# A change to a kernel

A Trainium2 kernel in Tile. Each change is traced through the code before it is run; then its result is given, and at the end why.

## The inputs

From the reference program:

~~~python
D_MODEL = 1024
BATCH = 1
SEQ = 512
DEPTH = 2
CHUNK = 64
N_MIXERS = 2
POOL_WINDOWS = (2, 4, 8, 16)
POOL_GROUPS = len(POOL_WINDOWS)
POOL_GW = D_MODEL // POOL_GROUPS
N_HEADS = 16
HEAD_DIM = D_MODEL // N_HEADS
LEFT_CHUNKS = 8
BAND_CHUNKS = LEFT_CHUNKS + 1
BAND = BAND_CHUNKS * CHUNK
REL_CLIP = 256
D_FF = 2816
CONV_W = 3
N_A = (DEPTH + 1) // 2
N_B = DEPTH // 2
EPS = 1e-6
kernel_name = "hybrid_pool_chunkattn_convffn"
_drawn_inputs = setup_inputs
def setup_inputs(seed: int = 0) -> dict:
    key = jax.random.key(seed)
    ks = jax.random.split(key, 16)
    f32 = jnp.float32
    D, F = D_MODEL, D_FF
    nrm = lambda k, shape, s: jax.random.normal(k, shape, f32) * s
    return {
        "x": nrm(ks[0], (BATCH, SEQ, D), 1.0),
        "mix_norm": 1.0 + nrm(ks[1], (DEPTH, D), 0.02),
        "ffn_norm": 1.0 + nrm(ks[2], (DEPTH, D), 0.02),
        "pool_w": nrm(ks[3], (N_A, POOL_GROUPS, POOL_GW, POOL_GW), POOL_GW ** -0.5),
        "pool_b": nrm(ks[4], (N_A, D), 0.02),
        "pool_scale": 1.0 + nrm(ks[5], (N_A, D), 0.1),
        "attn_wqkv": nrm(ks[6], (N_B, D, 3 * D), D ** -0.5),
        "attn_q_norm": 1.0 + nrm(ks[7], (N_B, HEAD_DIM), 0.02),
        "attn_k_norm": 1.0 + nrm(ks[8], (N_B, HEAD_DIM), 0.02),
        "attn_rel_bias": nrm(ks[9], (N_B, N_HEADS, 2 * REL_CLIP + 1), 0.1),
        "attn_wo": nrm(ks[10], (N_B, D, D), D ** -0.5),
        "ffn_w_gate": nrm(ks[11], (DEPTH, D, F), D ** -0.5),
        "ffn_w_val": nrm(ks[12], (DEPTH, D, F), D ** -0.5),
        "ffn_conv_w": nrm(ks[13], (DEPTH, CONV_W, F), CONV_W ** -0.5),
        "ffn_conv_b": nrm(ks[14], (DEPTH, F), 0.02),
        "ffn_w_out": nrm(ks[15], (DEPTH, F, D), F ** -0.5),
    }
def setup_inputs(seed=0):
    import zlib
    import numpy as np
    out = dict(_drawn_inputs(seed))
    spreads = {}
    factors = {'mix_norm': 3.529,
     'ffn_norm': 3.197,
     'pool_b': 2.811,
     'attn_q_norm': 8.0,
     'attn_k_norm': 8.0,
     'attn_rel_bias': 6.862,
     'ffn_conv_b': 4.829}
    for name, (base, spread) in spreads.items():
        noise = np.random.default_rng([zlib.crc32(name.encode()), seed]).standard_normal(out[name].shape)
        drawn = base * np.exp(spread * noise) if base else spread * noise
        out[name] = __import__('jax').numpy.asarray(drawn.astype(out[name].dtype))
    for name, factor in factors.items():
        out[name] = (out[name] * factor).astype(out[name].dtype)
    return out
~~~

## The kernel

This version passes the check below. Parts that the changes do not touch are left out, as marked.

~~~python
from contextlib import ExitStack, nullcontext
import concourse.bass as bass
import concourse.tile as tile
from concourse import mybir
from concourse._compat import with_exitstack
from concourse.masks import make_identity
F32 = mybir.dt.float32
F32R = mybir.dt.float32r
AF = mybir.ActivationFunctionType
OP = mybir.AluOpType
PSUM = bass.MemoryType.PSUM
P = 128
S = 512
D = 1024
KD = D // P
F = 2816
NF = F // P
H = 16
HD = 64
NPAIR = H // 2
TT = S // P
WINDOWS = (2, 4, 8, 16)
PADW = 16
BANDW = P + PADW
EPS = 1e-6
CLIP = 256
RLEN = 639
NEG = -1e30
HALF = S // 2
LINE, CONST = 512, 128
# ... lines 31 to 39 stand in the diff
PLACES = ("o.x1 q.c5 f.s2 o.x2 f.s3 o.x3 f.b11", "f.a1 f.h2 f.s4 o.l4 q.c6 n.load o.b22", "o.a3 f.h3 f.l2 o.a4 f.b21", "o.c0 f.a2 f.l3 f.a5 o.t4",
          "n.h1 f.h4 o.c1 o.v3 o.c2 o.v4 f.t2", "f.v1 o.c3 n.l1 f.v2 f.t3", "n.s1 o.c4 f.t1")
OUT = ((0, 5), (5, 6), (11, 6), (17, 5))
GM = 6
WAIT, HOLD = (0, 2, 4, 4), 3
C_MIXN = (0, 8)
C_FFNN = (16, 24)
C_PB, C_PS = 32, 40
C_CW = (48, 48 + 4 * NF)
C_QN = 48 + 8 * NF
C_KN = C_QN + 1
NCOL = C_KN + 1
@with_exitstack
def trunk(ctx: ExitStack, tc: tile.TileContext, xt, xT, cols, band, edge, poolw, gv, wout, wqk, wv, wo, rel, out):
    nc = tc.nc
    consts = ctx.enter_context(tc.tile_pool(name="consts", bufs=1))
    wp = ctx.enter_context(tc.tile_pool(name="wp", bufs=3))
    act = ctx.enter_context(tc.tile_pool(name="act", bufs=1))
    tmp = ctx.enter_context(tc.tile_pool(name="tmp", bufs=1))
    dram = ctx.enter_context(tc.tile_pool(name="dram", bufs=1, space=bass.MemoryType.DRAM))
    ps = ctx.enter_context(tc.tile_pool(name="ps", bufs=1, space=PSUM))
    X = [act.tile([P, S], F32, name=f"X{k}") for k in range(KD)]
    set1 = [act.tile([P, S], F32R, name=f"one{k}") for k in range(2 * KD)]
    two = [act.tile([P, 2 * S], F32R, name=f"two{k}") for k in range(KD)]
    set2 = [two[k // 2][:, k % 2 * S:(k % 2 + 1) * S] for k in range(2 * KD)]
    def psum(tag, name, bufs=2):
        return ps.tile([P, S], F32, name=name, tag=tag, bufs=bufs)
    tmp.tile([P, 32], F32, name="fill1")
    def g_tile(name):
        return tmp.tile([P, S], F32, name=name, tag="g", bufs=6)
    def split(raw, hi, lo, eng=None, eng_hi=None):
        if eng_hi:
            eng_hi.tensor_copy(hi, raw)
        else:
            nc.scalar.activation(hi, raw, AF.Copy)
        return (eng or nc.vector).tensor_sub(lo, raw, hi.bitcast(F32))
    def split_scaled(src, scale, hi, lo):
        nc.scalar.activation(hi, src, AF.Copy, scale=scale)
        nc.vector.scalar_tensor_tensor(lo, src, scale, hi.bitcast(F32), op0=OP.mult, op1=OP.subtract)
    def load_split(src, n, name, pool=None, eng=None, tag=(None, None), eng_hi=None):
        raw = wp.tile([P, 1024], F32, name=f"{name}_r", tag="wr")
        if pool:
            hi, lo = (pool.tile([P, n], F32R, name=f"{name}_{c}", tag=t, bufs=2 if t == "as" else 1) for c, t in zip("hl", tag))
        else:
            hi, lo = (wp.tile([P, 1024], F32R, name=f"{name}_{c}", tag=f"w{c}", bufs=2) for c in "hl")
        nc.sync.dma_start(raw[:, :n] if len(src.shape) == 2 else raw.rearrange("p (a b) -> p a b", a=src.shape[1]), src)
        split(raw[:, :n], hi[:, :n], lo[:, :n], eng, eng_hi)
        return hi, lo
    def mm3(o, sh, sl, mh, ml, first, last, **how):
        yield nc.tensor.matmul(o, sh, mh, start=first, stop=False, **how)
        yield nc.tensor.matmul(o, sh, ml, start=False, stop=False, **how)
        yield nc.tensor.matmul(o, sl, mh, start=False, stop=last, **how)
    def run(steps):
        step = None
        for step in steps:
            pass
        return step
    def rsqrt(a, y, t):
        nc.scalar.activation(t, a, AF.Ln)
        seed = nc.scalar.activation(y, t, AF.Exp, scale=-0.5)
        nc.vector.scalar_tensor_tensor(t, y, -0.5, y, op0=OP.mult, op1=OP.mult)
        nc.vector.tensor_mul(t, t, a)
        return seed, nc.vector.scalar_tensor_tensor(y, t, 1.5, y, op0=OP.add, op1=OP.mult)
    def small(name, n, tag="nw"):
        return tmp.tile([P, n], F32, name=name, tag=f"{tag}{n}", bufs=4)
    def sumsq(k, acc, name):
        sq = g_tile(f"{name}_sq{k}") if k else acc
        nc.scalar.activation(sq, X[k], AF.Square)
        if k:
            nc.gpsimd.tensor_add(acc, acc, sq)
    def frame_rstd(acc, name, then=None):
# ... lines 111 to 113 left out
        a, y, t_ = (small(f"{name}_{c}", TT) for c in "ayt")
        nc.vector.tensor_scalar(a, st[:, :TT], 1.0 / D, EPS, op0=OP.mult, op1=OP.add)
        if then:
            then()
        return y, *rsqrt(a, y, t_)
    def on_all(y, name, then=None):
        rb = psum("S", f"{name}_rb", 4)
        for t in range(TT):
            nc.tensor.transpose(rb[:, t * P:(t + 1) * P], y[:, t:t + 1].to_broadcast([P, P]), ident)
# ... lines 123 to 129 left out
    def mixer(sp):
        nc.scalar.preload_act_table_set("natural_log_exp_and_others")
        XT = [sp.tile([P, D], F32, name=f"xt{t}") for t in range(TT)]
# ... lines 133 to 135 left out
        rs = sp.tile([H, RLEN], F32, name="rs")
# ... lines 137 to 144 left out
        raws = [wp.tile([P, 1024], F32, name=f"gv0_0_{i}_r", tag="wr") for i in range(2)]
        for i in range(2):
            nc.sync.dma_start(raws[i], gv[0, 0, i])
        for k in range(KD):
            nc.sync.dma_start(X[k], xT[:, k, :])
# ... lines 150 to 163 left out
        a, y, t_ = (small(f"n0_{c}", TT) for c in "ayt")
        junk = [sp.tile([P, D], mybir.dt.bfloat16, name=f"junk{t}") for t in range(TT)]
        def squares(t, on_act, c=slice(0, D), at=None):
            o = ss[:, t:t + 1] if at is None else ss[:, at:at + 1]
            if on_act:
                nc.scalar.activation(junk[t][:, c], XT[t][:, c], AF.Square, scale=D ** -0.5, accum_out=o)
            else:
                nc.vector.tensor_tensor_reduce(out=junk[t][:, c], in0=XT[t][:, c], in1=XT[t][:, c], scale=1.0 / D, scalar=0.0,
                                               op0=OP.mult, op1=OP.add, accum_out=o)
        def hi(t, c=slice(0, D)):
            nc.scalar.activation(two[t][:, c], XT[t][:, c], AF.Copy, scale=y[:, t:t + 1])
        def lo(t):
            nc.vector.scalar_tensor_tensor(two[TT + t], XT[t], y[:, t:t + 1], two[t].bitcast(F32), op0=OP.mult, op1=OP.subtract)
        def eps(c):
            nc.vector.tensor_scalar(a[:, c], ss[:, c], EPS, None, op0=OP.add)
# ... lines 179 to 181 left out
        nc.vector.scalar_tensor_tensor(a[:, 0:1], ss[:, 0:1], EPS, ss[:, TT:TT + 1], op0=OP.add, op1=OP.add)
        nc.vector.tensor_copy(bd0[:, :, :BANDW], bd)
        rsqrt(a[:, 0:1], y[:, 0:1], t_[:, 0:1])
        nc.scalar.activation(bdr[:, :, P:P + BANDW], bd, AF.Copy)
# ... lines 186 to 193 left out
        rsqrt(a[:, 1:2], y[:, 1:2], t_[:, 1:2])
# ... lines 195 to 199 left out
        rsqrt(a[:, 2:TT], y[:, 2:TT], t_[:, 2:TT])
        pw = [sp.tile([P, 4 * S], F32R, name=f"pw{c}") for c in "hl"]
        zs = [slice(z * 1024, (z + 1) * 1024) for z in range(2)]
        nc.scalar.activation(pw[0][:, zs[0]], pwr[:, zs[0]], AF.Copy)
# ... lines 204 to 209 left out
        nc.scalar.activation(pw[0][:, zs[1]], pwr[:, zs[1]], AF.Copy)
        bs = consts.tile([P, KD], F32, name="bs")
        nc.vector.tensor_mul(bs, col[:, C_PB:C_PB + KD], col[:, C_PS:C_PS + KD])
        for k in range(4):
            nc.gpsimd.tensor_add(X[k], X[k], bs[:, k:k + 1].to_broadcast([P, S]))
        def bias(k):
            nc.scalar.activation(X[k], X[k], AF.Identity, bias=bs[:, k:k + 1])
# ... lines 217 to 244 left out
        def square(k):
            if k:
                sq.append(g_tile(f"f0_sq{k}"))
            nc.scalar.activation(sq[k], X[k], AF.Square)
            if 0 < k < 4:
                nc.gpsimd.tensor_add(acc, acc, sq[k])
        def parts_of(k):
            split_scaled(X[k], col[:, C_FFNN[0] + k:C_FFNN[0] + k + 1], set1[k], set1[KD + k])
        second = [(two[2 + 4 * i], two[3 + 4 * i]) for i in range(2)]
        for k in range(KD):
# ... lines 255 to 257 left out
            for c in range(2):
                s = slice(j * P, (j + 1) * P)
                run(mm3(o_, hi[:, c, s], lo[:, c, s], set1[2 * g + c], set1[KD + 2 * g + c], c == 0, c == 1))
            nc.vector.scalar_tensor_tensor(X[k], o_, col[:, C_PS + k:C_PS + k + 1], X[k], op0=OP.mult, op1=OP.add)
            if k in (1, 2):
                split(raws[k - 1], *first[k - 1])
# ... lines 264 to 267 left out
            if k == KD - 1:
                nc.scalar.activation(second[0][0], XT[0], AF.Copy)
# ... lines 270 to 273 left out
        nc.scalar.activation(second[1][0], XT[1], AF.Copy)
# ... lines 275 to 279 left out
        nc.gpsimd.tensor_scalar(rs[:, :384], rs[:, :384], -1.0, None, op0=OP.mult)
        nc.gpsimd.tensor_copy(rs[:, 384:], rs[:, 383:384].to_broadcast([H, RLEN - 384]))
        nc.gpsimd.dma_start(rdram, rs)
        nc.gpsimd.tensor_scalar(gq[:, 0:1], col[:, C_QN:C_QN + 1], -0.125, None, op0=OP.mult)
# ... lines 284 to 290 left out
    rdram = dram.tile([H, RLEN], F32, name="rdram")
    ET = mybir.EngineType
    with tc.tile_pool(name="start", bufs=1) as sp, tc.manual_schedule(engines={ET.PE, ET.DVE, ET.Activation, ET.Pool, ET.SP}):
        first, second, acc0 = mixer(sp)
    def prepare(XS, c, name):
        acc = g_tile(f"{name}_acc")
        for k in range(KD):
            split_scaled(X[k], col[:, c + k:c + k + 1], XS[k], XS[KD + k])
# ... lines 299 to 301 left out
    def ffn(l, first, pool, acc, summed=None):
# ... lines 303 to 316 left out
        def parts(raw, n, name, out_=False, later=False):
            if out_:
                hi, lo = (out_tile(f"{name}_{c}", c) for c in "hl")
            elif next(ring) == "w":
                hi, lo = (wp.tile([P, 1024], F32R, name=f"{name}_{c}", tag=f"w{c}", bufs=2) for c in "hl")
            else:
                hi, lo = (pool.tile([P, 1024], F32R, name=f"{name}_{c}", tag=f"b{c}", bufs=1) for c in "hl")
            if later:
                nc.scalar.activation(hi[:, :n], raw[:, :n], AF.Copy)
                return hi, lo, lambda: nc.vector.tensor_sub(lo[:, :n], raw[:, :n], hi[:, :n].bitcast(F32))
            split(raw[:, :n], hi[:, :n], lo[:, :n])
            return hi, lo
        def weights(f, i):
            return parts(raw_tile(f"gv{l}_{f}_{i}", gv[l, f, i]), 1024, f"gv{l}_{f}_{i}")
        def hidden(f, a, finish):
# ... lines 332 to 335 left out
            for j in range(1, 3):
                nc.vector.scalar_tensor_tensor(c[:, j:], a[:, :S - j], cw[2 - j], c[:, j:], op0=OP.mult, op1=OP.add)
# ... lines 338 to 345 left out
            nc.scalar.activation(slot[f][0], c, AF.Copy)
            yield
            nc.vector.tensor_sub(slot[f][1], c, slot[f][0].bitcast(F32))
        def early():
            o, w, at = {}, {}, 0
            n = KIND.count("u")
            units = [(f, k, i) for f in range(n) for k in range(KD) for i in range(2)]
            units[2 * KD:] = [(1, k, i) for i in range(2) for k in range(KD)]
            for at, (f, k, i) in enumerate(units):
                if f not in w:
                    if f == 1 and l == 0:
                        w[f] = second
                    else:
                        w[f] = []
                        for j in range(2):
                            with tc.issue_after((known if j else summed).ins) if f else nullcontext():
                                w[f].append(weights(f, j) if f else first[j])
# ... lines 363 to 366 left out
                if at == (19, 14)[l]:
                    order = tc.manual_schedule(engines={ET.DVE, ET.Activation}) if l == 0 else nullcontext()
                    order.__enter__()
                    then = (None, None)
                    if l == 0:
                        third = [parts(raw_tile(f"gv{l}_2_{i}", gv[l, 2, i]), 1024, f"gv{l}_2_{i}", later=True) for i in range(2)]
                        ready[2] = [(hi, lo) for hi, lo, _ in third]
# ... lines 374 to 376 left out
                if at == (22, 18)[l]:
# ... lines 378 to 380 left out
                    order.__exit__(None, None, None)
                hi, lo = w[f][i]
                s = slice(k * P, (k + 1) * P)
                run(mm3(o[f, i], hi[:, s], lo[:, s], set1[k], set1[KD + k], k == 0, k == KD - 1))
            for f in range(n):
# ... lines 386 to 391 left out
                run(hidden(f, a, finish))
            return h, seed, known, made
        B, ready = {}, {}
        def blocks(R):
            h = [x[:, z * S:(z + 1) * S] for x in (sum_tile("ha"), sum_tile("hb")) for z in range(2)]
            h += [out_tile(f"h{c}{z}", c).bitcast(F32)[:, :S] for z in range(2) for c in "hl"]
            with tc.high_priority(), tc.manual_schedule(engines={mybir.EngineType.DVE}):
                for k in range(KD + 2):
                    if k < KD:
                        nc.vector.scalar_tensor_tensor(h[k], X[k], col[:, C_FFNN[l] + k:C_FFNN[l] + k + 1], R, op0=OP.mult, op1=OP.mult)
# ... lines 402 to 414 left out
        def whole(raw, i, j, names):
            made = split(raw, *(slots[c][4 * i + j] for c in range(2)))
# ... lines 417 to 419 left out
        def plain(f):
            o = []
            for i in range(2):
                with ExitStack() as after:
# ... lines 424 to 426 left out
                    hi, lo = ready[f][i] if f in ready else weights(f, i)
                o.append(psum("S", f"gv{l}_{f}_{i}", 4))
                for k in range(KD):
                    s = slice(k * P, (k + 1) * P)
                    mm = run(mm3(o[i], hi[:, s], lo[:, s], *(slots[c][4 * (k % 4) + k // 4] for c in range(2)), k == 0, k == KD - 1))
                    if k % 2 and k < KD - 1:
                        yield mm
                if i == 0:
                    yield mm
            run(hidden(f, o[0], lambda c: nc.vector.tensor_mul(c, o[1], c)))
            yield mm
        def apart(f):
# ... lines 439 to 445 left out
            def product(hl, z, name):
                hi, lo = hl
                tag = next(banks)
                o = psum(tag, f"st{l}_{f}_{name}", 4 if tag == "S" else 2)[:, :HALF]
                cs = [slice((4 * z + i) * P, (4 * z + i + 1) * P) for i in range(4)]
                for i, c in enumerate(cs):
                    run(mm3(o, hi[:, c], lo[:, c], B[i, name][:, 0], B[i, name][:, 1], i == 0, i == 3))
                return o
# ... lines 454 to 457 left out
            w = parts(g, 1024, f"g1_{f}")
            nc.scalar.activation(x1, product(w, 0, "b11"), AF.Copy)
            yield
            nc.vector.tensor_add(a[:, :HALF], x1, product(w, 1, "b21"))
            yield
            w = parts(sa, 1024, f"g2_{f}")
            nc.scalar.activation(x5, product(w, 0, "t1"), AF.Copy)
            yield
            nc.vector.tensor_add(y6, x1, product(w, 1, "t2"))
            nc.vector.tensor_add(y5, y6, x5)
            yield
            w = parts(sb, 1024, f"g3_{f}")
            nc.vector.tensor_add(a[:, HALF:], y5, product(w, 0, "b22"))
            yield
            o = product(w, 1, "t3")[:, None, :].to_broadcast([P, 2, HALF])
            nc.vector.tensor_add(val.rearrange("p (h s) -> p h s", h=2), y.rearrange("p (h s) -> p h s", h=2), o)
            w = parts(a22, 512, f"g4_{f}")
            yield
            nc.vector.tensor_add(val[:, :HALF], val[:, :HALF], product(w, 0, "t4"))
            run(hidden(f, a, lambda c: nc.vector.tensor_mul(c, val, c)))
            yield
        def strassen(f):
# ... lines 480 to 485 left out
            def product(o, hl, z, name, first):
                hi, lo = hl
                cs = [slice((4 * z + i) * P, (4 * z + i + 1) * P) for i in range(4)]
                how = {"skip_group_check": not first}
                if not wide:
                    for i, c in enumerate(cs):
                        run(mm3(o[:, 0], hi[:, c], lo[:, c], B[i, name][:, 0], B[i, name][:, 1], first and i == 0, i == 3, **how))
                    return
                for i, c in enumerate(cs):
                    nc.tensor.matmul(o, hi[:, c], B[i, name], start=first and i == 0, stop=False, **how)
                for i, c in enumerate(cs):
                    nc.tensor.matmul(o[:, 0], lo[:, c], B[i, name][:, 0], start=False, stop=i == 3, **how)
            def flat(o):
                return o.rearrange("p c n -> p (c n)")
            def copy(x, o):
                if wide:
                    nc.scalar.activation(x, flat(o), AF.Copy)
                else:
                    nc.scalar.activation(x[:, :HALF], o[:, 0], AF.Copy)
            def add(x, o):
                if wide:
                    nc.vector.tensor_add(x, x, flat(o))
                else:
                    nc.vector.tensor_add(x[:, :HALF], x[:, :HALF], o[:, 0])
# ... lines 510 to 513 left out
            def load():
                nonlocal raws
                raws = [raw_tile(f"gv{l}_{f}_{i}", gv[l, f, i]) for i in range(2)]
            @step
            def h1():
                nonlocal w1
                w1 = parts(raws[0], 1024, f"g1_{f}", later=True)
# ... lines 521 to 524 left out
            def s1():
                nonlocal sa, sb
                sa, sb = (sum_tile(f"s{x}{f}") for x in "ab")
                nc.vector.tensor_add(sb[:, :S], raws[1][:, :S], raws[1][:, S:])
            @step
            def s2():
                nc.vector.tensor_sub(sa[:, :S], sb[:, :S], raws[0][:, :S])
            @step
            def s3():
                nc.vector.tensor_sub(sa[:, S:], raws[0][:, :S], raws[1][:, :S])
            @step
            def b11():
                nonlocal main
                main = bank("S", "m")
                product(main, w1[:2], 0, "b11", True)
            @step
            def a1():
                nonlocal a
# ... lines 543 to 545 left out
            def s4():
                nc.vector.tensor_sub(sb[:, S:], raws[0][:, S:], sa[:, :S])
            @step
            def h2():
                nonlocal w2
                w2 = parts(sa, 1024, f"g2_{f}", later=True)
# ... lines 552 to 555 left out
            def h3():
                nonlocal w3
                w3 = parts(sb, 1024, f"g3_{f}", later=True)
# ... lines 559 to 562 left out
            def b21():
                nonlocal side
                side = bank("P", "b")
                product(side, w1[:2], 1, "b21", True)
            @step
            def a2():
                add(a, side)
# ... lines 570 to 573 left out
            def t2():
                product(main, w2[:2], 0, "t2", False)
            @step
            def h4():
                nonlocal w4
                w4 = [tmp.tile([P, S], F32R, name=f"g4_{f}_{c}", tag="g", bufs=6) for c in "hl"]
                nc.scalar.activation(w4[0], raws[1][:, S:], AF.Copy)
            @step
            def l4():
                nc.vector.tensor_sub(w4[1], raws[1][:, S:], w4[0].bitcast(F32))
            @step
            def v1():
                nonlocal val
# ... lines 587 to 592 left out
            def t3():
                nonlocal side
                side = bank("S", "t")
                product(side, w2[:2], 1, "t3", True)
            @step
            def t1():
                product(main, w3[:2], 0, "t1", False)
            @step
            def x1():
                nonlocal x
# ... lines 603 to 605 left out
            def x2():
                add(x, side)
# ... lines 608 to 611 left out
            def b22():
                product(main, w3[:2], 1, "b22", False)
            @step
            def a3():
                nc.scalar.activation(a[:, HALF:], main[:, 0], AF.Copy)
# ... lines 617 to 621 left out
            def t4():
                product(side, w4, 0, "t4", False)
# ... lines 624 to 631 left out
            def c0():
                nonlocal gate
# ... lines 634 to 637 left out
            t["c6"] = lambda: run(gate)
            raws = w1 = w2 = w3 = w4 = sa = sb = main = side = a = val = x = gate = None
# ... lines 640 to 644 left out
        def output(g):
# ... lines 646 to 648 left out
            def halves(d):
                w.append(parts(asked.pop((g, d)), m * P, f"ow{l}_{g}_{d}", True, True))
# ... lines 651 to 658 left out
            for d in range(KD):
# ... lines 660 to 662 left out
                for i in range(m):
# ... lines 664 to 670 left out
                    yield from mm3(o, w[d][0][:, s], w[d][1][:, s], *slot[b + i], i == 0, i == m - 1)
                for fs in (slice(0, S),) if l == 0 or g < len(OUT) - 1 or d < KD - 1 else (slice(0, HALF), slice(HALF, S)):
                    nc.vector.tensor_add(X[d][:, fs], o[:, fs], X[d][:, fs])
                    if l == 1 and g == len(OUT) - 1:
                        nc.sync.dma_start(out[d * P:(d + 1) * P, fs], X[d][:, fs])
        def tour():
# ... lines 677 to 681 left out
            def place(f, k):
                for word in PLACES[k].split():
                    x, name = word.split(".")
                    step = steps_of(f + "qofn".index(x) - 2).get(name)
                    if step:
                        step()
            for f in range(KIND.index("s"), NF + 2):
                if f == KIND.index("s"):
                    for g in range(f):
                        if KIND[g] == "p":
                            yield from plain(g)
# ... lines 693 to 698 left out
                for k in range(7):
                    if (f, k) == (ORDERED, 0):
                        order.enter_context(tc.manual_schedule(engines={ET.DVE, ET.Activation, ET.SP}))
                    place(f, k)
                    if steps_of(f - 1 if k in (1, 3) else f):
                        yield
                    if (f, k) == (NF, 3):
                        order.close()
        with tc.manual_schedule(engines={mybir.EngineType.PE}):
            h, seed, known, made = early()
            queue, left, n = [], 0, 0
            order = ExitStack()
# ... lines 711 to 718 left out
            ends = [seq.index((b + m - 1, True)) + 1 for b, m in OUT]
            steps = tour()
            for g, (b, m) in enumerate(OUT):
                points = ends[g] - (ends[g - 1] if g else 0)
                hold = HOLD * 3 * OUT[g - 1][1] if g == len(OUT) - 1 else 0
                todo = left
                for at in range(1, points + 1):
# ... lines 726 to 733 left out
                    if at > wait:
                        due = (todo - hold) * (at - wait) // (points - wait)
                        while todo - left < due:
                            next(queue[0])
                            left -= 1
                if g == len(OUT) - 1:
                    run(steps)
                if g:
                    run(queue.pop(0))
                queue.append(output(g))
                next(queue[0])
                left = KD * 3 * m
            next(queue[0])
            run(queue.pop(0))
    def attention():
        XS = set2
        acc = prepare(XS, C_MIXN[1], "n1")
        O2 = {}
# ... lines 752 to 760 left out
        def products(ov, w, name, eng=None, evict=None):
            for kk in range(4):
                hi, lo = load_split(w[kk], 1024, f"{name}_{kk}", eng=eng)
                for c, t in [(c, t) for c in range(2) for t in range(TT)] if kk < 3 else [(c, t) for t in range(TT) for c in range(2)]:
# ... lines 765 to 767 left out
                    yield from mm3(ov[t], XS[k][:, q], XS[KD + k][:, q], hi[:, s], lo[:, s], k == 0, k == KD - 1)
                    if kk == 3 and c and evict:
                        evict(t)
        def project(c, banks="PQ"):
            nonlocal rcol
            ov = [psum(banks[t // 2], f"qk{c}_{t}", BANKS[banks]) for t in range(TT)]
            ss, a, y, t_ = (big.tile([P, 8 * TT], F32, name=f"qk{c}_{v}", tag="nw", bufs=4) for v in "sayt")
            s3, a3, y3 = (v.rearrange("p (t h) -> p t h", t=TT) for v in (ss, a, y))
            def squares(t):
                sq = g_tile(f"zs{c}_{t}")
                nc.scalar.activation(sq, Z[c, t].rearrange("p h d -> p (h d)"), AF.Square)
                nc.vector.tensor_reduce(s3[:, t, :], sq.rearrange("p (h d) -> p h d", d=HD), axis=mybir.AxisListType.X, op=OP.add)
            def evict(t):
# ... lines 781 to 784 left out
                else:
                    nc.scalar.activation(flat, ov[t], AF.Copy)
                late.append(lambda: squares(t))
            yield from products(ov, wqk[c], f"wqk{c}", nc.gpsimd if c else None, evict)
            if c == 0:
                rcol = frame_rstd(acc, "n1")[0]
                nc.vector.scalar_tensor_tensor(r2, rcol, 1.0 / HD, rcol, op0=OP.mult, op1=OP.mult)
            def norms():
                nc.vector.tensor_mul(a3, s3, r2[:, :, None].to_broadcast([P, TT, 8]))
                nc.vector.tensor_scalar(a, a, EPS, None, op0=OP.add)
                rsqrt(a, y, t_)
                nc.vector.tensor_mul(y3, y3, rcol[:, :, None].to_broadcast([P, TT, 8]))
                for t in range(TT):
                    nc.gpsimd.tensor_mul(Z[c, t], Z[c, t], y3[:, t, :, None].to_broadcast([P, 8, HD]))
            late.append(norms)
        def values(half, banks):
            ov = [psum(banks[t // 2], f"v{half}_{t}", BANKS[banks]) for t in range(TT)]
            def evict(t):
                for hh in range(2):
                    V[t, 2 * half + hh] = vt = set1[(t * 2 + half) * 2 + hh].rearrange("p (h a d) -> p h a d", h=4, a=2)
                    v4 = ov[t][:, hh * 256:(hh + 1) * 256].rearrange("p (h d) -> p h d", d=HD)
                    for e in range(2):
                        split_scaled(v4[:, e::2, :], rcol[:, t:t + 1], vt[:, e::2, e, :], vt[:, e::2, 1 - e, :])
            yield from products(ov, wv[half], f"wv{half}", evict=evict)
        def last_output(after):
            for d in range(KD):
                hi, lo = w[18 + d // 4]
                o = psum("PQ"[d % 2], f"wo{d}_6")
                for p in (6, 7):
                    s = slice((d % 4 * 2 + p - 6) * P, (d % 4 * 2 + p - 5) * P)
                    yield from mm3(o, hi[:, s], lo[:, s], XS[p], XS[KD + p], p == 6, p == 7)
                nc.vector.tensor_add(X[d], o, X[d])
                if d == 0:
                    parts(19)
                after(d)
        def channel_major(p, i):
# ... lines 821 to 828 left out
            nc.scalar.activation(zs, zt, AF.Copy, scale=gq[:, i:i + 1])
            yield
            nc.scalar.activation(zh, zs, AF.Copy)
# ... lines 832 to 848 left out
        def tile_of(h, t):
# ... lines 850 to 859 left out
            nc.vector.tensor_tensor_reduce(out=s_, in0=sc[:, :n], in1=BT[h % 2][:, :n][:, ::-1], scale=1.0,
                                           scalar=3e38, op0=OP.add, op1=OP.min, accum_out=mx[:, 0:1])
            yield "bias"
            nc.scalar.activation(s_, s_, AF.Exp, scale=-1.0, bias=mx[:, 0:1], accum_out=mx[:, 1:2])
            yield "exp"
            nc.vector.reciprocal(mx[:, 2:3], mx[:, 1:2])
            yield "recip"
            nc.scalar.activation(s_, s_, AF.Copy, scale=mx[:, 2:3])
            yield "scale"
            tp = psum("S", f"tp{h}_{t}", 4)
            for j in range(t + 1):
                nc.tensor.transpose(tp[:, j * P:(j + 1) * P], s_[:, j * P:(j + 1) * P], ident)
            yield "turn"
            hi, lo = (x[:, t:4 * t + 1:3] for x in PT[h % 2])
            tq = tp[:, :n].rearrange("p (j q) -> p j q", q=P)
            nc.scalar.activation(hi, tq, AF.Copy)
            yield "hi"
            nc.vector.tensor_sub(lo, tq, hi.bitcast(F32))
            yield "lo"
        def mix(h):
            p, e = divmod(h, 2)
            hs = slice(e * HD, (e + 1) * HD)
            oo = psum("S", f"oo{h}", 4)
            if p not in O2:
                O2[p] = big.tile([P, S], F32, name=f"o2_{p}", tag="o2", bufs=4)
            for c in range(2):
                for j in range(TT):
                    nc.tensor.matmul(oo[:, j * P:], V[j, h // 4][:, h % 4].rearrange("p a d -> p (a d)"),
                                     PT[e][c][:, 4 * j:3 * j + TT].rearrange("p t q -> p (t q)"),
                                     start=j == 0 and c == 0, stop=j == TT - 1 and c == 1)
            ob = g_tile(f"ob{h}")
            other = slice(HD - e * HD, 2 * HD - e * HD)
            def copy():
                nc.scalar.activation(ob[hs], oo[other], AF.Copy)
                later("D", add)
            def add():
                nc.vector.tensor_add(O2[p][hs], oo[hs], ob[hs])
                if e:
                    mixed.add(p)
                    split_pairs()
            later("A", copy)
        Z, QK, SM = {}, {}, {}
        rcol, r2, late = None, small("r2", TT), []
        run(project(0, "SS"))
        while late:
            late.pop(0)()
        run(values(0, "PQ"))
# ... lines 907 to 913 stand in the diff
            raws[k] = wp.tile([P, 1024], F32, name=f"hw{k}_r", tag="wr")
            src = sources[k]
# ... lines 916 to 937 stand in the diff
            if k + 2 < len(sources):
# ... lines 939 to 945 stand in the diff
                if t % 2:
                    nc.vector.tensor_copy(flat, ov[t])
                else:
                    nc.scalar.activation(flat, ov[t], AF.Copy)
                copied.add((c, t))
                later("A", lambda: square(t))
            def square(t):
                if not sums:
                    sums.update((v, big.tile([P, 8 * TT], F32, name=f"qk{c}_{v}", tag="nw", bufs=4)) for v in "sayt")
                sq = g_tile(f"zs{c}_{t}")
                nc.scalar.activation(sq, Z[c, t].rearrange("p h d -> p (h d)"), AF.Square)
                later("D", lambda: reduce(t, sq))
            def three(v):
# ... lines 959 to 980 stand in the diff
            for kk in range(4):
                k = 4 * (c - 1) + kk
                hi, lo = w[k]
                n = 0
                for c2, t in [(c2, t) for c2 in range(2) for t in range(TT)] if kk < 3 else [(c2, t) for t in range(TT) for c2 in range(2)]:
                    if t not in ov:
                        assert c == 1 or (c - 1, t) in copied, (c, t, place, copied, waiting)
                        ov[t] = psum("PQ"[t // 2], f"qk{c}_{t}")
                    x = 2 * kk + c2
# ... lines 990 to 995 stand in the diff
                            parts(k + 1)
                        yield mm
                    if kk == 3 and c2:
# ... lines 999 to 1039 stand in the diff
        def fill(upto):
            nonlocal cur, done
            while cur < len(fillers):
                g, n, a, b = fillers[cur]
                due = n * (upto - a) / (b - a)
                if cur == 3:
                    due = 104 * (upto - a) / (nb - a) if upto < nb else 104 + 5.6 * (upto - nb) if upto < nb + 5 else 132 + 3 * (upto - nb - 5)
                while done < min(due, n):
                    next(g)
                    done += 1
                if upto < b:
                    return
                run(g)
                cur, done = cur + 1, 0
        gens = {}
        def step(j, name):
            if 0 <= j < nb:
                if j not in gens:
                    assert all((tiles_[j][0] // 2, i) in QK for i in range(2))
                    gens[j] = tile_of(*tiles_[j])
                assert next(gens[j]) == name
# ... lines 1061 to 1069 stand in the diff
        def split_pairs():
            nonlocal split_asked
            while split_asked in mixed and len(used) > 8 + split_asked // 2:
                split_pair(split_asked)
                split_asked += 1
        def stages(p, i):
            g = channel_major(p, i)
            assert p // 2 == 0 or p // 2 in scaled
            next(g)
            def scale():
                next(g)
# ... lines 1081 to 1088 stand in the diff
            fill(0)
# ... lines 1090 to 1108 stand in the diff
                step(i - LAG - 1, "lo")
                step(i - 1, "recip")
                extra("D")
                fill(i + 0.9)
                j2 = i - LAG - LAGM
                if 0 <= j2 < nb and j2 % TT == TT - 1:
# ... lines 1115 to 1125 stand in the diff
    def last_pairs(rest, c, name):
        def parts_of(k):
            split_scaled(X[k], col[:, c + k:c + k + 1], set1[k], set1[KD + k])
        sq = []
        def square(k):
            sq.append(big.tile([P, S], F32, name=f"{name}_sq{k}", tag="a", bufs=2) if k > 5 else g_tile(f"{name}_sq{k}"))
            nc.scalar.activation(sq[k], X[k], AF.Square)
        def add(k):
            return nc.vector.tensor_add(sq[0], sq[0], sq[k])
        def behind(d):
            if d:
                parts_of(d - 1)
            if 1 < d < KD - 1:
                square(d - 2)
        with tc.manual_schedule(engines={mybir.EngineType.DVE}):
            run(rest(behind))
            add(1)
            parts_of(KD - 1)
            for k in range(KD - 3, KD):
                square(k)
            for k in range(2, KD):
                summed = add(k)
        acc = sq[0]
        return acc, summed
    with tc.tile_pool(name="b0", bufs=1) as big:
        ffn(0, first, big, acc0)
    with tc.tile_pool(name="ba", bufs=1) as big:
        rest = attention()
    with tc.tile_pool(name="b1", bufs=1) as big:
        first = first_weights(1, big)
        ffn(1, first, big, *last_pairs(rest, C_FFNN[1], "f1"))
def kernel(x, mix_norm, ffn_norm, pool_w, pool_b, pool_scale, attn_wqkv, attn_q_norm, attn_k_norm,
           attn_rel_bias, attn_wo, ffn_w_gate, ffn_w_val, ffn_conv_w, ffn_conv_b, ffn_w_out):
    import numpy as np
    import concourse.bacc as bacc
    from concourse.bass_utils import run_bass_kernel_spmd
    def tiles(v):
        return np.asarray(v).reshape(-1, P).T
    def chunks(w, ko, mo):
        w = np.asarray(w)
        kk, m = w.shape
        return w.reshape(kk // P, P, m // mo, mo).transpose(2, 1, 0, 3).reshape(m // mo, P, (kk // P) * mo)
    xt = np.asarray(x)[0].reshape(TT, P, D)
    lag = np.arange(P + PADW)[None, :] - np.arange(P)[:, None]
    band = np.stack([((lag >= 0) & (lag < w)) / w - (lag == 0) for w in WINDOWS], 1).astype(np.float32)
    i, j = np.arange(PADW)[:, None], np.arange(PADW)[None, :]
    edge = np.stack([np.where((i <= j) & (j < w - 1), 1.0 / (j + 1) - 1.0 / w, 0.0) for w in WINDOWS], 1).astype(np.float32)
    xT = np.asarray(x)[0].T.reshape(KD, P, S).transpose(1, 0, 2)
    cols = [tiles(mix_norm[0]), tiles(mix_norm[1]), tiles(ffn_norm[0]), tiles(ffn_norm[1]),
            tiles(pool_b[0]), tiles(pool_scale[0])]
    for l in range(2):
        per = [np.asarray(ffn_conv_w[l][j]).reshape(NF, P) for j in range(3)] + [np.asarray(ffn_conv_b[l]).reshape(NF, P)]
        cols.append(np.stack(per, 0).transpose(2, 1, 0).reshape(P, 4 * NF))
    cols += [np.concatenate([np.asarray(v[0])] * 2)[:, None] for v in (attn_q_norm, attn_k_norm)]
    poolw = np.asarray(pool_w)[0].reshape(4, 2, P, 256).transpose(2, 0, 1, 3).reshape(P, 4, 512)
    gv = np.stack([np.stack([chunks(ffn_w_gate[l], D, P), chunks(ffn_w_val[l], D, P)], 1) for l in range(2)])
    wout = np.stack([chunks(ffn_w_out[l], F, P) for l in range(2)])
    wqkv = np.asarray(attn_wqkv)[0]
    wqk = wqkv[:, :2 * D].reshape(4, 2, P, 2, 4, 256).transpose(4, 0, 2, 1, 3, 5).reshape(4, 4, P, 2 * S)
    wv = wqkv[:, 2 * D:].reshape(4, 2, P, 2, S).transpose(3, 0, 2, 1, 4).reshape(2, 4, P, 2 * S)
    wo = chunks(np.asarray(attn_wo)[0], D, P)
# ... lines 1187 to 1192 left out
    res = nc.dram_tensor("outT", (D, S), F32, kind="ExternalOutput").ap()
# ... lines 1194 to 1197 left out
~~~

## The check

Each version is built for the chip and then run in the instruction-level simulator with its race detector on. The run must end, and the outputs must be finite and agree with the reference within bounds. A version can fail by a data race, a semaphore race, a deadlock, NaN or inf, wrong values, a read of memory that it has not written, or a refusal by the build. The simulator fills memory that was never written with NaN and refuses most reads of bytes that still belong to an earlier tile. Tile gives a tile its slot at its first write; tiles of one tag take their slots in the order in which the code first writes them, while other ready work may be reordered; a deadlock over slots is found when the kernel is built.

## Change 1, to the kernel above

~~~diff
--- before.py
+++ after.py
@@ -31,9 +31,9 @@
 WARM = 15
 BANKS = {"PQ": 2, "SS": 4}
 LAG, LAGM = 3, 2
-FE = (3.5, 19.5, 35.5)
+FE = (3, 19, 35)
 FO = LAG + 6
-CM = (1, 2)
+CM = ((0, 1), (2, 3))
 KIND = "uuppp" + "s" * 17
 WIDE = range(7, NF)
 ORDERED = 7
@@ -907,7 +907,8 @@
         for i in range(2):
             run(channel_major(0, i))
         biases(0)
-        w, raws = {}, {}
+        w, raws, ready = {}, {}, set()
+        place = 0
         sources = [wqk[c, kk] for c in range(1, 4) for kk in range(4)]
         sources += [wo[d:d + n, :, a:b].rearrange("d p m -> p d m") for a, b, n in ((0, 4 * P, 2), (4 * P, 6 * P, 4), (6 * P, KD * P, 4)) for d in range(0, KD, n)]
         def ask(k):
@@ -916,22 +917,33 @@
             nc.sync.dma_start(raws[k] if len(src.shape) == 2 else raws[k].rearrange("p (a b) -> p a b", a=src.shape[1]), src)
         def parts(k):
             w[k] = [wp.tile([P, 1024], F32R, name=f"hw{k}_{c}", tag=f"w{c}", bufs=2) for c in "hl"]
-            split(raws[k], *w[k], None if k == 19 else nc.gpsimd, nc.gpsimd if 12 <= k < 19 else None)
+            hi, lo = w[k]
+            ready.add(k)
+            def make_hi():
+                nc.scalar.activation(hi, raws[k], AF.Copy)
+            def make_lo():
+                (nc.gpsimd if 12 <= k < 19 else nc.vector).tensor_sub(lo, raws[k], hi.bitcast(F32))
+                ready.add(k)
+            if place == 0 or k == 19:
+                make_hi()
+                make_lo()
+            else:
+                ready.discard(k)
+                later("A", lambda: (make_hi(), later("G" if k >= 12 else "D", make_lo)))
         run(values(1, "SS"))
         ask(0)
         ask(1)
         parts(0)
         tiles_ = [(h, t) for h in range(H) for t in range(TT)]
         nb = len(tiles_)
-        place = 0
-        waiting = {"A": [], "D": [], "S": []}
+        waiting = {"A": [], "D": [], "G": [], "S": []}
         mixed, kept, moved, scaled = set(), set(), set(), set()
         def later(engine, fn, n=1):
             waiting[engine].append((place + n, fn))
         def extra(engine, all_=False):
             n = 0
             q = waiting[engine]
-            while q and q[0][0] <= place and (n == 0 or all_ or n < 2 and (place < 16 or len(q) > (1 if engine == "D" else 3))):
+            while q and q[0][0] <= place and (n == 0 or all_ or n < 2 and (place < 16 or len(q) > (1 if engine in "DG" else 3))):
                 q.pop(0)[1]()
                 n += 1
         def chunk(k):
@@ -939,7 +951,7 @@
                 ask(k + 2)
         def project_heads(c):
             ov = {}
-            sums = {}
+            sums, summed = {}, []
             def copy(t):
                 Z[c, t] = z = big.tile([P, 8, HD], F32, name=f"z{c}_{t}", tag="z", bufs=8)
                 flat = z.rearrange("p h d -> p (h d)")
@@ -959,22 +971,24 @@
                 return sums[v].rearrange("p (t h) -> p t h", t=TT)
             def reduce(t, sq):
                 nc.vector.tensor_reduce(three("s")[:, t, :], sq.rearrange("p (h d) -> p h d", d=HD), axis=mybir.AxisListType.X, op=OP.add)
-                if t == TT - 1:
-                    later("D", norm)
+                summed.append(t)
+                if len(summed) == TT:
+                    later("G", norm)
             def norm():
-                nc.vector.tensor_mul(three("a"), three("s"), r2[:, :, None].to_broadcast([P, TT, 8]))
-                nc.vector.tensor_scalar(sums["a"], sums["a"], EPS, None, op0=OP.add)
+                nc.gpsimd.tensor_mul(three("a"), three("s"), r2[:, :, None].to_broadcast([P, TT, 8]))
+                nc.gpsimd.tensor_scalar(sums["a"], sums["a"], EPS, None, op0=OP.add)
                 later("A", seed)
             def seed():
                 nc.scalar.activation(sums["t"], sums["a"], AF.Ln)
                 nc.scalar.activation(sums["y"], sums["t"], AF.Exp, scale=-0.5)
-                later("D", better)
+                later("G", better)
             def better():
                 a, y, t_ = (sums[v] for v in "ayt")
-                nc.vector.scalar_tensor_tensor(t_, y, -0.5, y, op0=OP.mult, op1=OP.mult)
-                nc.vector.tensor_mul(t_, t_, a)
-                nc.vector.scalar_tensor_tensor(y, t_, 1.5, y, op0=OP.add, op1=OP.mult)
-                nc.vector.tensor_mul(three("y"), three("y"), rcol[:, :, None].to_broadcast([P, TT, 8]))
+                nc.gpsimd.tensor_mul(t_, y, y)
+                nc.gpsimd.tensor_mul(t_, t_, a)
+                nc.gpsimd.tensor_scalar(t_, t_, -0.5, 1.5, op0=OP.mult, op1=OP.add)
+                nc.gpsimd.tensor_mul(y, t_, y)
+                nc.gpsimd.tensor_mul(three("y"), three("y"), rcol[:, :, None].to_broadcast([P, TT, 8]))
                 for t in range(TT):
                     nc.gpsimd.tensor_mul(Z[c, t], Z[c, t], three("y")[:, t, :, None].to_broadcast([P, 8, HD]))
                 scaled.add(c)
@@ -990,6 +1004,7 @@
                     s, q = slice(c2 * S, (c2 + 1) * S), slice(t * P, (t + 1) * P)
                     for mm in mm3(ov[t], XS[x][:, q], XS[KD + x][:, q], hi[:, s], lo[:, s], x == 0, x == KD - 1):
                         n += 1
+                        assert k in ready
                         if n == 1:
                             chunk(k)
                         if n == 8:
@@ -999,41 +1014,30 @@
                         later("D" if t % 2 else "A", lambda t=t: copy(t))
                 used.append(k)
         def output_heads(ps_, k, nd, late):
-            o = {}
+            o, left = {}, {d: len(ps_) for d in range(KD)}
+            last = ps_[-1]
+            order = [(d, p) for d in range(late) for p in ps_[:-1]] + [(d, last) for d in range(late)]
+            order += [(d, p) for d in range(late, KD) for p in ps_]
             count = 0
-            def product(d, p):
-                nonlocal count
-                assert p in kept
+            for d, p in order:
+                assert p in kept and k + d // nd in ready
                 if d not in o:
                     o[d] = psum("PQ"[d % 2], f"wo{d}_{ps_[0]}")
                 hi, lo = w[k + d // nd]
                 s = slice((d % nd * len(ps_) + p - ps_[0]) * P, (d % nd * len(ps_) + p - ps_[0] + 1) * P)
-                for mm in mm3(o[d], hi[:, s], lo[:, s], XS[p], XS[KD + p], p == ps_[0], p == ps_[-1]):
+                for mm in mm3(o[d], hi[:, s], lo[:, s], XS[p], XS[KD + p], p == ps_[0], p == last):
+                    if count % 24 == 0:
+                        chunk(k + count // 24)
+                    if count % 24 == (15 if late and count // 24 == 1 else 8):
+                        parts(k + count // 24 + 1)
                     count += 1
-                    if count % 24 == 1:
-                        chunk(k + count // 24)
-                    if count % 24 == 8:
-                        parts(k + count // 24 + 1)
                     yield mm
-            def add(d):
-                later("D", lambda: nc.vector.tensor_add(X[d], o[d], X[d]))
-            for d in range(0, KD, late):
-                for p in ps_[:-1] if late > 1 and d == 0 else ps_:
-                    for e in range(d, d + late) if late > 1 and d == 0 else (d,):
-                        yield from product(e, p)
-                if late > 1 and d == 0:
-                    for e in range(late):
-                        yield from product(e, ps_[-1])
-                        add(e)
-                else:
-                    add(d)
-                    for e in range(d + 1, d + late):
-                        for p in ps_:
-                            yield from product(e, p)
-                        add(e)
+                left[d] -= 1
+                if not left[d]:
+                    later("D", lambda d=d: nc.vector.tensor_add(X[d], o[d], X[d]))
         def outputs():
-            yield from output_heads(range(4), 12, 2, 2)
-            yield from output_heads((4, 5), 16, 4, 1)
+            yield from output_heads(range(4), 12, 2, 3)
+            yield from output_heads((4, 5), 16, 4, 0)
         copied, used = set(), []
         fillers = [(project_heads(1), 96, -3, FE[0]), (project_heads(2), 96, FE[0], FE[1]), (project_heads(3), 96, FE[1], FE[2]), (outputs(), 144, FE[2], nb + FO)]
         cur, done = 0, 0
@@ -1061,9 +1065,9 @@
         def split_pair(p):
             def hi():
                 nc.scalar.activation(XS[p], O2[p], AF.Copy)
-                later("D", lo)
+                later("G", lo)
             def lo():
-                nc.vector.tensor_sub(XS[KD + p], O2[p], XS[p].bitcast(F32))
+                nc.gpsimd.tensor_sub(XS[KD + p], O2[p], XS[p].bitcast(F32))
                 kept.add(p)
             later("A", hi)
         split_asked = 0
@@ -1081,8 +1085,10 @@
                 later("A", high)
             def high():
                 next(g)
+                later("G", low)
+            def low():
                 next(g)
-                later("S", lambda: run(g), 5 if i else 4)
+                later("S", lambda: run(g), 4 if i else 3)
             later("A", scale)
         order = {mybir.EngineType.PE, mybir.EngineType.DVE, mybir.EngineType.Activation, mybir.EngineType.Pool, mybir.EngineType.SP}
         with tc.manual_schedule(engines=order):
@@ -1090,19 +1096,22 @@
             for i in range(nb + LAG + LAGM):
                 place = 2 * i
                 step(i, "scores")
-                if i % 4 == 2 and i // 4 + 1 < H:
+                if i % 4 == 0 and i // 4 + 1 < H:
                     biases(i // 4 + 1)
                 extra("S")
+                extra("G")
                 step(i - LAG - 1, "hi")
                 step(i - 1, "exp")
                 extra("A")
                 extra("D")
                 step(i, "bias")
                 fill(i + 0.45)
-                if i % 8 in CM and i // 8 + 1 < NPAIR:
-                    stages(i // 8 + 1, CM.index(i % 8))
+                steps_at = CM[i // 8 % 2]
+                if i % 8 in steps_at and i // 8 + 1 < NPAIR:
+                    stages(i // 8 + 1, steps_at.index(i % 8))
                 place = 2 * i + 1
                 extra("S")
+                extra("G")
                 step(i - 2, "scale")
                 extra("A")
                 step(i - LAG, "turn")
@@ -1115,11 +1124,12 @@
                     mix(tiles_[j2][0])
                 fill(i + 1)
                 split_pairs()
-            while waiting["A"] or waiting["D"] or cur < len(fillers):
+            while waiting["A"] or waiting["D"] or waiting["G"] or cur < len(fillers):
                 place += 1
                 assert not waiting["S"]
                 extra("A", True)
                 extra("D", True)
+                extra("G", True)
                 fill(min(place / 2 + 0.5, nb + FO))
         assert len(kept) == NPAIR
         return last_output
~~~

### Trace

1. The hunks, in order.
   - Constants: `FE` becomes (3, 19, 35) and `CM` a pair of pairs.
   - `parts`: hi and lo of `w[k]` (tags `wh`, `wl`, bufs 2) go through queues, with a set `ready`. `place = 0` moves up and queue "G" appears.
   - `project_heads`: `summed` list. `norm` and `better` move to Pool on the `nw` tiles. New `assert k in ready`.
   - `output_heads`: new order list, `late` 3 and 0, PSUM tags P and Q.
   - `split_pair`: lo moves to Pool. `stages`: `low` is split off and the S delays become 4 and 3.
   - Loop: `biases` at i%4 == 0, `extra("G")` twice per trip, `steps_at`. The drain also covers "G".

2. Names. Is `later` called before it exists? `parts(0)` runs with `place` 0 and takes `make_hi(); make_lo()`, so `later` is not touched. `hi, lo` are bound per call and `raws[k]` is keyed by k, so the closures hold the right tiles. `ready` is this function's own set. Closed.

3. Early filler. Generator 1 runs 96 matmuls from -3 to 3, 16 per trip. `fill(0)` does 48 and `fill(0.45)` does 56. The 56th has n == 8 of k = 2, so `parts(3)` still runs at place 0, at once. k = 3 starts at matmul 73, after that. The 80th falls in `fill(2)` at place 3, so `parts(4)` queues hi for place 4.

4. Is k = 4 ready when first read? Queue A at place 4 holds high(1,1), copy(0), hi(4). Two run, since place < 16, leaving hi(4). At place 5 hi(4) runs and queues lo in D for 6. At place 6 `extra("D")` precedes `fill(3.45)`. Generator 2 has due 0 at upto 3, so its first matmul is in `fill(3.45)`. The lo is issued just before, and `assert k in ready` holds. The asserts `(c - 1, t) in copied` are met too: copy(0) at 4, copy(1) at 5, copy(2) at 6 or 7, copy(3) at 6 or 7, against reads of t = 0..3 at places 6, 7, 8, 9.

5. Middle weights. At 6 matmuls per trip the 16 from n == 8 to the next k take 2.67 trips, about 5 places. Hi and lo need two places plus backlog. A crowded case is k = 12: matmul 80 of generator 3 falls at place 64, with copy(0), hi(12) and the scale for pair 5 all due at 65. Copy(0) runs at 65, hi(12) at 66, lo from G at 67. Output matmul 1 comes at place 70. Closed.

6. Slots of `wh`/`wl`. `w[k+1]` takes the slot of `w[k-1]`, whose matmuls were issued before n == 8 of k. In the first output call `w[12]` is also read late: order (0..2, p 0..2), then (0..2, 3). d 0 and 1 use k = 12, counts 0–17 and 27–32. d = 2 uses k = 13, counts 18–26 and 33–35. `parts(14)` comes at count 39 because of the 15, after the last read of `w[12]` at 32. d = 4 begins k = 14 at count 48, nine matmuls or 2.5 trips later. k = 13 is asked at count 8 and read at 18, 2.8 trips later. `w[16]` at count 80 takes the slot of `w[14]`, last read at 71.

7. Raw slots (`wr`, bufs 3). `chunk(k)` asks k+2 over raw k-1, whose split was queued during chunk k-2 and is asserted ready before k-1 is used. The last writer and readers are therefore issued first. Closed.

8. PSUM P/Q, 2 buffers each. d = 0, 1, 2 occupy P, Q, P together. d = 3 takes Q, d = 4 needs d = 0's P slot, whose add was queued after count 29, so long before count 48. Each accumulation starts at p == ps_[0] and stops at `last`, in its own bank, with no second group there. `lambda d=d` binds the right d. Closed.

9. `assert p in kept`. Pair 3 ends with head 7, mixed at i = 36. Its copy, add, hi and Pool lo take about four places plus backlog, near place 80. Its first use, count 27, is at 35 + 27/3.586 = 42.5, place 85. Pairs 4 and 5 mix at i = 44 and 52, against count 96 at i = 61.8. `split_pairs` needs `len(used) > 8 + p // 2`, so `XS[p]` is overwritten after generator 3's reads of it have been issued. The change from 2 to 3 pays for the longer Pool chain.

10. Norm chain. Was `t == TT - 1` replaced safely? `len(summed) == TT` waits for all four reduces, a stronger condition. On Pool: t = y·y, t·a, then -0.5·t + 1.5, then y·t. The old form was (-0.5·y·y·a + 1.5)·y, the same value. Operands are fp32 SBUF `nw` tiles, `r2` and `rcol`, none PSUM, so the Trainium skill's GPSIMD page bar on PSUM is not met. Core k serves the same 16 partitions in each, so the cross-core staleness warning does not apply, and Tile adds the waits.

11. `scaled` before `stages`. c = 1 finishes near place 12, p = 2 needs it at i = 10, place 20. c = 2 ends its products at place 37 and six more queue steps follow. p = 4 is at i//8 = 3, odd, so i = 26, place 52. c = 3 ends at place 69, p = 6 at i = 42, place 84. Closed by `CM`'s second pair.

12. Generator steps in `stages`. Old `high` called `next(g)` twice, then queued `run(g)`. Now one each in `high` and `low`, with S delay one less, so the sum is equal. Pair 2 second half: stage at place 22, scale 23, high 24, low 25, S at 28, against the QK assert at place 32. Three places of slack remain. The engine of the lo step is in the left-out lines, but its line is unchanged.

13. S banks (4). At i%8 == 0 a `zt` now precedes the `oo` of mix. At the turn of the next trip the live ones are old tp, oo, second zt and new tp, which is four if the first zt was copied. Its scale is due two places earlier, and even behind copy(0) and hi(12) it is issued at place 67, before that trip's turn. At the next scores, oo, zt, tp and the new one again make four. A wait of tp on an old `lo` resolves, since that does not depend on the new tp. Could the A backlog grow further? `len(q) > 3` lets two run per place. No cycle found.

14. The `g` tag (6). `low` holds a tile one place longer. Live together are two stages, up to two `zs{c}_{t}` squares, one `ob`. The hidden lines of `channel_major` keep the exact total out of reach. `nw` tiles of c are all finished before c+1 first squares.

15. `biases(h+1)` at i = 4h. It replaces the table of head h-1, whose last read is `step(i, "bias")` at i = 4h-1, issued earlier. Closed.

16. Drain. The loop runs while A, D, G or fillers remain. The last pair's add queues hi in A and that queues lo in G, so `len(kept) == NPAIR` is reached. `parts(18)` is queued at output count 128 and drained there. `parts(19)` takes the direct branch.

17. Weighing. No ordering, slot or legality fault was found. The riskiest new access is the first read of `w[4]`, whose lo is issued in the same place just before, closed by `extra("D")` ahead of `fill(i + 0.45)` and guarded by the assert. What remains is a tight queue count under backlog, in lines partly left out. The forecast is that the version passes.

Verdict before the run: it passes the check (chance of passing: 84 in 100).

### Result

The version passed the check. It also gave the right result on a Trainium2 chip.

## Why change 1 passed

A near version read memory that it had not written, or went out of bounds:

~~~text
RuntimeError: Attempt to read data for sbuf tensor qk2_s_4802 (id: 684) accessed memory that's potentially conflicting with
  - qk1_s_4338 (line 966, id: 612)
~~~

From that version to this one:

~~~diff
--- before.py
+++ after.py
@@ -952,5 +952,5 @@
         def project_heads(c):
             ov = {}
-            sums = {}
+            sums, summed = {}, []
             def copy(t):
                 Z[c, t] = z = big.tile([P, 8, HD], F32, name=f"z{c}_{t}", tag="z", bufs=8)
@@ -972,5 +972,6 @@
             def reduce(t, sq):
                 nc.vector.tensor_reduce(three("s")[:, t, :], sq.rearrange("p (h d) -> p h d", d=HD), axis=mybir.AxisListType.X, op=OP.add)
-                if t == TT - 1:
+                summed.append(t)
+                if len(summed) == TT:
                     later("G", norm)
             def norm():
~~~

`norm` reads all four columns of `three("s")`, so each `reduce(t, sq)` must be issued before it. The queues do not keep t in order. An odd t copies through "D" and an even t through "A", and "A" also carries the `make_hi` and `stages` work with mostly one entry per place from place 16. `copy(3)` can therefore pass a delayed `copy(2)`, putting `square(3)` first.

If the squares swap, `reduce(3)` queues `norm` in "G". At the next place `extra("G")` stands before `extra("D")`, so `norm` would be issued ahead of `reduce(2)`. `if len(summed) == TT:` prevents it, because only the last reduce queues `norm`.

The near version differs only there, with `if t == TT - 1:`. Its message has a read of `qk2_s` meeting `qk1_s`. Tag `nw` has 4 buffers and each c takes four tiles ("sayt"), so `qk2_s` reuses the slot of `qk1_s`, and an unwritten column still holds the old tile's bytes. That the missing column was t = 2 is likely; the message does not say.

The kernel before the change had the same test, but its `norm` went into "D": with swapped adjacent squares, `reduce(2)` already stood ahead in that one queue. The deciding rule comes from the code's queue order and the message.

The trace in hindsight. Step 10 decided it: it found that `len(summed) == TT` "waits for all four reduces, a stronger condition". It did not show that t can arrive out of order, nor that "G" runs before "D", which is why the condition is needed.

Step 12 is false in "low 25, S at 28". The second half has i = 1, so the delay is 4 and the entry is due at 29; against place 32 that leaves the three places it states.

Steps 12, 13 and 14 rested on left-out lines of `channel_major` and partly guessed backlog. The pass settles their doubts about the QK assert, S banks and `g` slots for this build in the simulator; the chip run gave the right result.

To carry over. When a completion step moves to another software queue, check whether its trigger names the last index or counts all producers, and run the queues in their per-place order with a backlog that swaps two producers.
